# A change to a kernel

A Trainium2 kernel in raw Bass. Each change is traced through the code before it is run; then its result is given, and at the end why.

## The inputs

From the reference program:

~~~python
D_MODEL = 1024
BATCH = 1
SEQ = 512
DEPTH = 1
MEM_LEN = 256
EPS = 1e-6
GLA_HEADS = 4
GLA_DV = D_MODEL // (2 * GLA_HEADS)
GLA_DK = GLA_DV // 2
GLA_LOWRANK = 16
GLA_GATE_NORM = 16.0
GLA_CHUNK = 64
CONV_WIDTH = 4
SB_HEADS = 8
SB_DH = D_MODEL // (2 * SB_HEADS)
SB_BLOCK = 128
GLA_QK_W = GLA_HEADS * GLA_DK
GLA_V_W = GLA_HEADS * GLA_DV
SB_W = SB_HEADS * SB_DH
MIX_W = GLA_V_W + SB_W
CONV_W = 2 * GLA_QK_W + GLA_V_W
IN_COLS = CONV_W + GLA_V_W + GLA_LOWRANK + 3 * SB_W
X_HEADS = 4
X_DH = D_MODEL // X_HEADS
PEER_HEADS = 8
PEER_NKEYS = 128
PEER_N = PEER_NKEYS * PEER_NKEYS
PEER_DKEY = 256
PEER_TOPK = 16
PEER_TOKEN_BLOCK = 128
kernel_name = "hybrid_gla_stickbreak_peer_block"
_drawn_inputs = setup_inputs
def setup_inputs(seed: int = 0) -> dict:
    key = jax.random.key(seed)
    ks = jax.random.split(key, 21)
    f32 = jnp.float32
    def nrm(k, shape, scale):
        return jax.random.normal(k, shape, f32) * scale
    def gain(k, shape):
        return 1.0 + 0.02 * jax.random.normal(k, shape, f32)
    return {
        "x": nrm(ks[0], (BATCH, SEQ, D_MODEL), 1.0),
        "mem": nrm(ks[1], (BATCH, MEM_LEN, D_MODEL), 1.0),
        "mix_norm_g": gain(ks[2], (DEPTH, D_MODEL)),
        "w_in": nrm(ks[3], (DEPTH, D_MODEL, IN_COLS), D_MODEL ** -0.5),
        "gla_conv_w": nrm(ks[4], (DEPTH, CONV_WIDTH, CONV_W), CONV_WIDTH ** -0.5),
        "gla_gate_w": nrm(ks[5], (DEPTH, GLA_LOWRANK, GLA_QK_W), GLA_LOWRANK ** -0.5),
        "gla_gate_b": nrm(ks[6], (DEPTH, GLA_QK_W), 0.1),
        "gla_out_norm_g": gain(ks[7], (DEPTH, GLA_DV)),
        "sb_out_norm_g": gain(ks[8], (DEPTH, SB_W)),
        "w_out": nrm(ks[9], (DEPTH, MIX_W, D_MODEL), MIX_W ** -0.5),
        "xattn_norm_g": gain(ks[10], (DEPTH, D_MODEL)),
        "mem_norm_g": gain(ks[11], (DEPTH, D_MODEL)),
        "w_xq": nrm(ks[12], (DEPTH, D_MODEL, X_HEADS * X_DH), D_MODEL ** -0.5),
        "w_xkv": nrm(ks[13], (DEPTH, D_MODEL, 2 * X_HEADS * X_DH), D_MODEL ** -0.5),
        "w_xo": nrm(ks[14], (DEPTH, X_HEADS * X_DH, D_MODEL), (X_HEADS * X_DH) ** -0.5),
        "ffn_norm_g": gain(ks[15], (DEPTH, D_MODEL)),
        "peer_w_q": nrm(ks[16], (DEPTH, D_MODEL, PEER_HEADS * PEER_DKEY), D_MODEL ** -0.5),
        "peer_sub_keys": nrm(ks[17], (DEPTH, PEER_HEADS, 2, PEER_NKEYS, PEER_DKEY // 2), (PEER_DKEY // 2) ** -0.5),
        "peer_u": nrm(ks[18], (DEPTH, PEER_N, D_MODEL), D_MODEL ** -0.5),
        "peer_v": nrm(ks[19], (DEPTH, PEER_N, D_MODEL), PEER_HEADS ** -0.5),
        "final_norm_g": gain(ks[20], (D_MODEL,)),
    }
def setup_inputs(seed=0):
    import zlib
    import numpy as np
    out = dict(_drawn_inputs(seed))
    spreads = {}
    factors = {'gla_gate_b': 4.031,
     'gla_out_norm_g': 4.199,
     'sb_out_norm_g': 3.213,
     'xattn_norm_g': 8.0,
     'mem_norm_g': 7.178,
     'ffn_norm_g': 21.274,
     'final_norm_g': 8.721}
    for name, (base, spread) in spreads.items():
        noise = np.random.default_rng([zlib.crc32(name.encode()), seed]).standard_normal(out[name].shape)
        drawn = base * np.exp(spread * noise) if base else spread * noise
        out[name] = __import__('jax').numpy.asarray(drawn.astype(out[name].dtype))
    for name, factor in factors.items():
        out[name] = (out[name] * factor).astype(out[name].dtype)
    return out
~~~

## The kernel

This version passes the check below. Parts that the changes do not touch are left out, as marked.

~~~python
from contextlib import ExitStack
import numpy as np
import concourse.bass as bass
from concourse import mybir
F32 = mybir.dt.float32
F32R = mybir.dt.float32r
U32 = mybir.dt.uint32
ALU = mybir.AluOpType
ACT = mybir.ActivationFunctionType
AX = mybir.AxisListType
P = 128
D = 1024
DC = D // P
T = 512
TB = T // P
M = 256
MB = M // P
EPS = 1e-6
GH, GDK, GDV, LOWRANK = 4, 64, 128, 16
# ... lines 20 to 22 left out
SH, SD = 8, 64
XH, XD = 4, 256
PH, NKEYS, TOPK = 8, 128, 16
HP = 2 * PH
SLOTS = PH * TOPK
HALF = T // 2
NEG = -3.0e38
# ... lines 30 to 34 left out
V_MIX, V_XA, V_MEM, V_FFN, V_CONV, V_GATEB, V_GLAG, V_SBG = 0, 8, 16, 24, 32, 64, 66, 67
# ... lines 36 to 38 left out
SOFF = [0, 512, 896, 1152]
SLEN = [512, 384, 256, 128]
STOT = 1280
class Counts:
    def __init__(self):
        self.full = 0
# ... lines 45 to 47 left out
class Groups:
    def __init__(self, counts, plan, banks=8):
        self.banks, self.at, self.value, self.who = banks, {}, [], []
# ... lines 51 to 62 left out
    def bank(self, name):
        return self.at[name] % self.banks
    def full(self, name):
        return self.base + self.at[name] + 1
    def read(self, name):
        n = self.at[name]
        return self.who[n], self.value[n]
# ... lines 70 to 76 stand in the diff
    def sb(stack, name, shape, dt=F32):
        return stack.enter_context(nc.sbuf_tensor(name, shape, dt))
    psum_full = sem("psum_full")
    act_evac = sem("act_evac")
    dve_evac = sem("dve_evac")
    evac = {"act": act_evac, "dve": dve_evac}
    act_chain, dve_chain, pool_chain = sem("act_chain"), sem("dve_chain"), sem("pool_chain")
    tile_loaded = [sem(f"tile_loaded{s}") for s in range(RAW)]
    w_hi_done, w_split = sem("w_tile_hi"), sem("w_tile_split")
    small_loaded = sem("small_loaded")
    stored = sem("stored")
    C = Counts()
    loads = [0]
    steps = {"act": 0, "dve": 0, "pool": 0}
    chains = {"act": act_chain, "dve": dve_chain, "pool": pool_chain}
    def link(eng, who, ins):
        steps[who] += 1
        ins.then_inc(chains[who], 1)
        eng.wait_ge(chains[who], steps[who])
    psum = [top.enter_context(nc.psum_tensor(f"bank{b}", [P, 512], F32)) for b in range(8)]
    iota_t = sb(top, "iota", [P, P])
    slot_t = sb(top, "slot_t", [P, 3, T])
    main = ExitStack()
    const = sb(main, "const", [P, NCONST])
    vec = sb(main, "vec", [P, NVEC])
    act_t = sb(main, "act_t", [P, DC, T])
    ident = const[:, C_ID:C_ID + P]
# ... lines 104 to 106 left out
    iota16 = const[:, C_IOTA16:C_IOTA16 + TOPK]
# ... lines 108 to 132 left out
    def opened(pe, g, name):
        old = g.before(name)
        if old:
            pe.wait_ge(evac[old[0]], old[1])
        return psum[g.bank(name)]
# ... lines 138 to 172 stand in the diff
                        wait_read(act, g, (t, nc_chunks - 4))
                        cols = slice(t * P, (t + 1) * P)
# ... lines 175 to 182 stand in the diff
                link(dve, "dve", nc.vector.tensor_tensor(stat[:, 3, :], stat[:, 2, :], stat[:, 2, :], ALU.mult))
# ... lines 184 to 201 stand in the diff
                        nc.vector.tensor_tensor(
                            dst[:, chunk0 + c:chunk0 + c + 4, t * P:(t + 1) * P],
                            psum[g.bank((t, c))][:].rearrange("p (c t) -> p c t", c=4), gain,
                            ALU.mult).then_inc(dve_evac, 1)
                    if parts and t >= 1:
                        low_part(t - 1)
                if parts:
                    low_part(nt - 1)
            @block.tensor
            def _(pe):
                for t in range(nt):
                    pe.wait_ge(d_scaled, t + 1)
# ... lines 214 to 221 stand in the diff
        nc.tensor.matmul(bank, lhs(1), rhs(0), start=start, stop=False)
        nc.tensor.matmul(bank, lhs(0), rhs(1), start=False, stop=False)
        return nc.tensor.matmul(bank, lhs(0), rhs(0), start=False, stop=stop)
    def projected(pe, g, name, w, tile, x, n):
        bank = opened(pe, g, name)
# ... lines 227 to 231 left out
        bank = opened(pe, g, name)
# ... lines 233 to 239 left out
    zg = sb(dense, "zg", [P, 2, T])
    og = sb(dense, "og", [P, TB, GH * GDV])
    s_q = sb(dense, "s_q", [P, SH // 2, T])
    s_k = sb(dense, "s_k", [P, SH // 2, T])
    s_v = sb(dense, "s_v", [P, TB, SH * SD])
# ... lines 245 to 251 stand in the diff
    gate_w = sb(stage, "gate_w", [LOWRANK, 2 * P])
    low = sb(stage, "low", [LOWRANK, T])
    conv = sb(stage, "conv", [P, 2, T])
    conv_done, conv_silu = sem("conv_done"), sem("conv_silu")
    plan = [("low", "act")] + [(("conv", n), "dve") for n in range(4)] + [("gate0", "act"), ("gate1", "act")]
# ... lines 257 to 266 left out
    with nc.Block() as block:
        @block.sync
        def _(sp):
            sp.dma_start(w_low[:], A["w_low"]).then_inc(small_loaded, 16)
            sp.dma_start(gate_w[:], A["gate_w"]).then_inc(small_loaded, 16)
            load_tiles(sp, 0, 4 * Q_OUT)
# ... lines 273 to 324 left out
        def _(act):
# ... lines 326 to 338 left out
            for t in range(TB):
                act.wait_ge(psum_full, g.full(("og", t)))
                nc.scalar.activation(og[:, t, :], psum[g.bank(("og", t))][:], ACT.Silu).then_inc(act_evac, 1)
            for n in range(4 * Q_SBK, 4 * Q_SBV):
                tile_hi(act, w, n, 0)
            for n in range(4):
                act.wait_ge(psum_full, g.full(("sq", n)))
                nc.scalar.activation(s_q[:, n, :], psum[g.bank(("sq", n))][:], ACT.Identity,
                                     scale=float(SD) ** -0.5).then_inc(act_evac, 1)
# ... lines 348 to 353 stand in the diff
    lv_e = sb(stage, "lv_e", [P, 2, 2 * T])
# ... lines 355 to 370 left out
    S = {n: sem(n) for n in names}
    plan = [(("vt", x), "act") for x in range(GH)]
# ... lines 373 to 381 left out
    with nc.Block() as block:
        @block.sync
        def _(sp):
            sp.dma_start(masks[:], A["masks"]).then_inc(small_loaded, 16)
# ... lines 386 to 529 left out
        def _(pe):
# ... lines 531 to 580 left out
            for x in range(GH):
                bank = opened(pe, g, ("gt", x))
                for t in range(TB):
                    last = nc.tensor.transpose(bank[:, t * P:(t + 1) * P], o_gla[:, t, x * GDV:(x + 1) * GDV], ident)
# ... lines 585 to 684 stand in the diff
                for s in range(TB):
                    piece = buf[:, SOFF[s]:SOFF[s] + P]
# ... lines 687 to 707 stand in the diff
        with nc.Block() as block:
            @block.sync
            def _(sp):
                load_tiles(sp, 4 * q0, 4 * q0 + 8)
            @block.tensor
            def _(pe):
                for t in range(TB):
                    pe.wait_ge(x_split, t + 1)
                    for half in range(2):
                        projected_natural(pe, g, (t, half), w, q0 + half, x, t)
            @block.scalar
            def _(act):
                for t in range(TB):
                    cols = slice(t * P, (t + 1) * P)
                    nc.scalar.activation(x[0][:, :, cols], act_t[:, :, cols], ACT.Identity).then_inc(x_hi_done, 1)
# ... lines 723 to 728 stand in the diff
                    cols = slice(t * P, (t + 1) * P)
                    dve.wait_ge(x_hi_done, t + 1)
                    nc.vector.tensor_tensor(x[1][:, :, cols], act_t[:, :, cols], x[0][:, :, cols].bitcast(F32),
                                            ALU.subtract).then_inc(x_split, 1)
# ... lines 733 to 735 left out
                for t in range(TB):
                    for half in range(2):
                        dve.wait_ge(psum_full, g.full((t, half)))
                        o = h[:, t, 512 * half:512 * half + 512]
# ... lines 740 to 745 stand in the diff
    xq = sb(xa, "xq", [P, DC, T])
    stage = ExitStack()
    mem = sb(stage, "mem", [P, MB, D])
# ... lines 749 to 753 left out
        def _(sp):
            sp.dma_start(mem[:], A["mem"]).then_inc(small_loaded, 16)
            sp.wait_ge(small_loaded, loads[0] + 16)
    loads[0] += 16
    norm_transpose("nmem", mem, MB, D, V_MEM, mem_t, parts=m2)
    plan = [(("k", n), "dve") for n in range(DC)]
# ... lines 760 to 764 left out
    with nc.Block() as block:
        @block.sync
        def _(sp):
            load_tiles(sp, 4 * Q_XK, 4 * Q_XQ)
        @block.tensor
        def _(pe):
            for n in range(DC):
                projected(pe, g, ("k", n), w, 4 * Q_XK + n, m2, M)
            for q in range(2):
                for t in range(MB):
                    projected_natural(pe, g, ("v", q, t), w, Q_XV + q, m2, t)
        @block.scalar
        def _(act):
            for n in range(4 * Q_XK, 4 * Q_XQ):
                tile_hi(act, w, n, 4 * Q_XK)
        @block.vector
        def _(dve):
            for n in range(SPLIT):
                tile_lo(dve, w, 4 * Q_XK + n)
            for n in range(DC):
                dve.wait_ge(psum_full, g.full(("k", n)))
                nc.vector.tensor_copy(xk[:, n, :], psum[g.bank(("k", n))][:, 0:M]).then_inc(dve_evac, 1)
                tile_lo(dve, w, 4 * Q_XV + n)
            for half in range(2):
                for t in range(MB):
                    dve.wait_ge(psum_full, g.full(("v", half, t)))
                    nc.vector.tensor_copy(xv[:, t, 512 * half:512 * half + 512],
                                          psum[g.bank(("v", half, t))][:]).then_inc(dve_evac, 1)
# ... lines 793 to 799 stand in the diff
        tile_last[4 * Q_XQ + n] = g.full(n)
    with nc.Block() as block:
        @block.sync
        def _(sp):
            load_tiles(sp, 4 * Q_XQ, 4 * Q_XO)
        @block.tensor
        def _(pe):
            for n in range(DC):
                projected(pe, g, n, w, 4 * Q_XQ + n, x2, T)
        @block.vector
        def _(dve):
            for n in range(4 * Q_XQ, 4 * Q_XO):
                tile_lo(dve, w, n)
        @block.scalar
        def _(act):
            for n in range(4 * Q_XQ, 4 * Q_XO):
                tile_hi(act, w, n, 4 * Q_XQ)
            for n in range(DC):
                act.wait_ge(psum_full, g.full(n))
                nc.scalar.activation(xq[:, n, :], psum[g.bank(n)][:], ACT.Identity).then_inc(act_evac, 1)
    stage.close()
    stage = ExitStack()
# ... lines 822 to 826 left out
    plan = []
# ... lines 828 to 834 left out
    with nc.Block() as block:
# ... lines 836 to 866 left out
        def _(act):
            for i in range(XH + 1):
                if i < XH:
# ... lines 870 to 872 left out
                    for t in range(TB):
                        b = psum[g.bank(("s", i, t // 2))]
                        ins = nc.scalar.activation(prob[:, i % 2, t, :], b[:, (t % 2) * M:(t % 2 + 1) * M], ACT.Exp,
                                                   bias=xst[:, i, 1, t:t + 1], scale=XSCALE,
                                                   accum_out=xst[:, i, 2, t:t + 1])
# ... lines 878 to 885 left out
        def _(dve):
            for i in range(XH + 1):
                if i < XH:
                    for u in range(2):
                        dve.wait_ge(psum_full, g.full(("s", i, u)))
                        ins = nc.vector.reduce_max(xst[:, i, 0, 2 * u:2 * u + 2],
                                                   psum[g.bank(("s", i, u))][:].rearrange("p (t m) -> p t m", t=2),
                                                   axis=AX.X)
# ... lines 894 to 897 left out
                    nc.vector.tensor_tensor(prob[:, i % 2], prob[:, i % 2],
                                            xst[:, i, 3, :].unsqueeze(2).to_broadcast([P, TB, M]),
                                            ALU.mult).then_inc(x_norm, 1)
                if i >= 1:
                    for c in range(2):
                        dve.wait_ge(psum_full, g.full(("o", i - 1, c)))
                        nc.vector.tensor_copy(act_t[:, 2 * (i - 1) + c, :],
                                              psum[g.bank(("o", i - 1, c))][:]).then_inc(dve_evac, 1)
# ... lines 906 to 929 stand in the diff
    with nc.Block() as block:
        @block.sync
        def _(sp):
            sp.dma_start(keys[:], A["keys"]).then_inc(small_loaded, 16)
            sp.dma_start(h_scratch, h[:]).then_inc(stored, 16)
            for half in range(2):
                sp.dma_start(xf_scratch[:, half], act_t[:, :, half * HALF:(half + 1) * HALF]).then_inc(stored, 16)
            load_tiles(sp, 4 * Q_PQ, NTILES)
            sp.wait_ge(stored, 48)
        @block.tensor
        def _(pe):
            for i in range(HP + 1):
                if i < HP:
                    projected(pe, g, ("q", i), w, 4 * Q_PQ + i, x2, T)
                if i >= 1:
                    if i == 1:
                        pe.wait_ge(small_loaded, loads[0] + 16)
                    wait_read(pe, g, ("q", i - 1))
                    bank = opened(pe, g, ("s", i - 1))
                    for t in range(TB):
# ... lines 950 to 955 stand in the diff
                tile_hi(act, w, 4 * Q_PQ + n, 4 * Q_PQ)
            for i in range(HP + 1):
                if i < HP:
# ... lines 959 to 961 left out
                    nc.scalar.activation(pq[:, i % 2, :], psum[g.bank(("q", i))][:], ACT.Identity).then_inc(act_evac, 1)
                    if i + SPLIT < HP:
                        tile_hi(act, w, 4 * Q_PQ + i + SPLIT, 4 * Q_PQ)
                if i >= 1:
                    act.wait_ge(psum_full, g.full(("s", i - 1)))
                    if i >= 3:
# ... lines 968 to 1096 stand in the diff
    G = sb(peer, "gates", [P, NKEYS, HALF])
    raw = sb(peer, "raw", [P, 4, D])
# ... lines 1099 to 1109 left out
        sem(x) for x in ("u_done", "v_done", "gelu_done", "w_mult", "w_hi_done", "w_ready", "y_read"))
# ... lines 1111 to 1117 left out
        stage = ExitStack()
# ... lines 1119 to 1121 left out
            def _(sp):
                sp.dma_start(x_raw, xf_scratch[:, half]).then_inc(x_loaded, 16)
# ... lines 1124 to 1164 left out
        stage = ExitStack()
# ... lines 1166 to 1305 left out
        hh, sq, gf = raw[:, 0:2], raw[:, 2], raw[:, 3]
# ... lines 1307 to 1309 left out
            def _(sp):
                sp.dma_start(hh, h_scratch[:, 2 * half:2 * half + 2, :]).then_inc(f_h, 16)
                sp.dma_start(gf, A["final_g"].partition_broadcast(P)).then_inc(f_g, 16)
                sp.wait_ge(f_sq, 2 * half + 2)
                sp.dma_start(out[:, 2 * half:2 * half + 2, :], hh).then_inc(stored, 16)
                sp.wait_ge(stored, 16 * (half + 4))
# ... lines 1316 to 1336 left out
            def _(act):
                act.wait_ge(y_read, half + 1)
                for t in range(2):
                    nc.scalar.activation(sq, hh[:, t, :], ACT.Square, accum_out=st[:, 0, t:t + 1]).then_inc(f_ss, 1)
                    act.wait_ge(f_ss, 4 * half + t + 1)
                act.wait_ge(f_ss, 4 * half + 3)
                nc.scalar.activation(st[:, 2, :], st[:, 1, :], ACT.Sqrt).then_inc(f_ss, 1)
# ... lines 1344 to 1392 left out
    A = {k: nc.dram_tensor("in_" + k, v.shape, mybir.dt.from_np(v.dtype), kind="ExternalInput").ap()
         for k, v in arrays.items()}
# ... lines 1395 to 1398 left out
~~~

## The check

Each version is built for the chip and then run in the instruction-level simulator with its race detector on. The run must end, and the outputs must be finite and agree with the reference within bounds. A version can fail by a data race, a semaphore race, a deadlock, NaN or inf, wrong values, a read of memory that it has not written, or a refusal by the build. The simulator fills memory that was never written with NaN and refuses most reads of bytes that still belong to an earlier tile.

## Change 1, to the kernel above

~~~diff
--- before.py
+++ after.py
@@ -70,7 +70,7 @@
     def before(self, name):
         n = self.at[name] - self.banks
         return None if n < 0 else (self.who[n], self.value[n])
-def layer(nc, A, out):
+def layer(nc, A, out, stop_after=None, probe=None):
     top = ExitStack()
     def sem(name):
         return top.enter_context(nc.semaphore(name))
@@ -138,35 +138,46 @@
     def wait_read(eng, g, name):
         who, value = g.read(name)
         eng.wait_ge(evac[who], value)
+    x_block = [sem(f"x_block{t}") for t in range(TB)]
+    ssq = sb(main, "ssq", [P, TB])
     with nc.Block() as block:
         @block.sync
         def _(sp):
-            sp.dma_start(h[:], A["x"]).then_inc(small_loaded, 16)
+            for t in range(TB):
+                sp.dma_start(h[:, t], A["x"][:, t]).then_inc(x_block[t], 16)
             sp.dma_start(const[:], A["const"]).then_inc(small_loaded, 16)
             sp.dma_start(iota_t[:], A["iota"]).then_inc(small_loaded, 16)
             sp.dma_start(vec[:], A["vec"]).then_inc(small_loaded, 16)
             for n in range(RAW):
                 load_tile(sp, n)
-            sp.wait_ge(small_loaded, 64)
-    loads[0] = 64
-    def norm_transpose(name, src, nt, width, gain_at, dst, chunk0=0, parts=None):
+            sp.wait_ge(small_loaded, 48)
+    loads[0] = 48
+    def rsqrt_mean(dve, stack, name, var, n):
+        pass
+    def norm_transpose(name, src, nt, width, gain_at, dst, chunk0=0, parts=None, summed=None, loaded=None):
         nc_chunks = width // P
         stack = ExitStack()
         sq = sb(stack, name + "_sq", [P, width])
         stat = sb(stack, name + "_stat", [P, 5, nt])
-        xs = sb(stack, name + "_xs", [P, nt, width])
+        diag = sb(stack, name + "_diag", [P, nt, P])
+        total = stat[:, 0, :] if summed is None else summed
         a_sum, a_sqrt, d_scaled = sem(name + "_sum"), sem(name + "_sqrt"), sem(name + "_scaled")
         a_hi, d_lo = sem(name + "_hi_done"), sem(name + "_lo_done")
         plan = [((t, c), "dve") for t in range(nt) for c in range(0, nc_chunks, 4)]
         g = Groups(C, plan)
+        sums = nt if summed is None else 0
         with nc.Block() as block:
             @block.scalar
             def _(act):
-                for t in range(nt):
-                    nc.scalar.activation(sq[:], src[:, t, :], ACT.Square,
-                                         accum_out=stat[:, 0, t:t + 1]).then_inc(a_sum, 1)
-                    act.wait_ge(a_sum, t + 1)
-                act.wait_ge(a_sum, nt + 1)
+                if summed is None:
+                    for t in range(nt):
+                        if loaded:
+                            act.wait_ge(loaded[t], 16)
+                        if t:
+                            act.wait_ge(a_sum, t)
+                        nc.scalar.activation(sq[:], src[:, t, :], ACT.Square,
+                                             accum_out=stat[:, 0, t:t + 1]).then_inc(a_sum, 1)
+                act.wait_ge(a_sum, sums + 1)
                 nc.scalar.activation(stat[:, 2, :], stat[:, 1, :], ACT.Sqrt).then_inc(a_sqrt, 1)
                 if parts:
                     for t in range(nt):
@@ -175,8 +186,9 @@
                         nc.scalar.activation(parts[0][:, :, cols], dst[:, :, cols], ACT.Identity).then_inc(a_hi, 1)
             @block.vector
             def _(dve):
-                dve.wait_ge(a_sum, nt)
-                nc.vector.tensor_scalar(stat[:, 1, :], stat[:, 0, :], 1.0 / width, EPS, ALU.mult,
+                if sums:
+                    dve.wait_ge(a_sum, sums)
+                nc.vector.tensor_scalar(stat[:, 1, :], total, 1.0 / width, EPS, ALU.mult,
                                         ALU.add).then_inc(a_sum, 1)
                 dve.wait_ge(a_sqrt, 1)
                 link(dve, "dve", nc.vector.reciprocal(stat[:, 2, :], stat[:, 2, :]))
@@ -184,18 +196,15 @@
                 link(dve, "dve", nc.vector.tensor_tensor(stat[:, 3, :], stat[:, 3, :], stat[:, 1, :], ALU.mult))
                 link(dve, "dve", nc.vector.tensor_scalar(stat[:, 3, :], stat[:, 3, :], -0.5, 1.5, ALU.mult, ALU.add))
                 link(dve, "dve", nc.vector.tensor_tensor(stat[:, 4, :], stat[:, 3, :], stat[:, 2, :], ALU.mult))
-                def scale(t):
-                    nc.vector.tensor_scalar(xs[:, t, :], src[:, t, :], stat[:, 4, t:t + 1], None,
+                for t in range(nt):
+                    nc.vector.tensor_scalar(diag[:, t, :], ident, stat[:, 4, t:t + 1], None,
                                             ALU.mult).then_inc(d_scaled, 1)
                 def low_part(t):
                     cols = slice(t * P, (t + 1) * P)
                     dve.wait_ge(a_hi, t + 1)
                     nc.vector.tensor_tensor(parts[1][:, :, cols], dst[:, :, cols], parts[0][:, :, cols].bitcast(F32),
                                             ALU.subtract).then_inc(d_lo, 1)
-                scale(0)
                 for t in range(nt):
-                    if t + 1 < nt:
-                        scale(t + 1)
                     for c in range(0, nc_chunks, 4):
                         dve.wait_ge(psum_full, g.full((t, c)))
                         gain = vec[:, gain_at + c:gain_at + c + 4].unsqueeze(2).to_broadcast([P, 4, P])
@@ -214,8 +223,9 @@
                     for c in range(0, nc_chunks, 4):
                         bank = opened(pe, g, (t, c))
                         for k in range(4):
-                            last = nc.tensor.transpose(bank[:, k * P:(k + 1) * P],
-                                                       xs[:, t, (c + k) * P:(c + k + 1) * P], ident)
+                            last = nc.tensor.matmul(bank[:, k * P:(k + 1) * P],
+                                                    src[:, t, (c + k) * P:(c + k + 1) * P], diag[:, t, :],
+                                                    start=True, stop=True)
                         last.then_inc(psum_full, 1)
         stack.close()
     def three(bank, lhs, rhs, start, stop):
@@ -245,7 +255,7 @@
     mixer = dense
     stage = ExitStack()
     x2 = pair(stage, "xn", [P, DC, T])
-    norm_transpose("nx", h, TB, D, V_MIX, act_t, parts=x2)
+    norm_transpose("nx", h, TB, D, V_MIX, act_t, parts=x2, loaded=x_block)
     w = pair(stage, "w_in", [P, SPLIT, DC, P])
     qkv = act_t
     w_low = sb(stage, "w_low", [P, DC, LOWRANK])
@@ -348,6 +358,8 @@
                 tile_hi(act, w, 4 * Q_SBV + n, 0)
     loads[0] += 32
     stage.close()
+    if probe:
+        probe("proj", dict(qkv=qkv, zg=zg, og=og, s_q=s_q, s_k=s_k, s_v=s_v))
     stage = ExitStack()
     masks = sb(stage, "masks", [P, len(LEVELS) + 1, P], U32)
     cum = sb(stage, "cum", [P, 2, TB, P])
@@ -585,100 +597,101 @@
                 last.then_inc(psum_full, 1)
     loads[0] += 16
     stage.close()
+    if probe:
+        probe("gla", dict(act_t=act_t))
     stage = ExitStack()
-    zb = sb(stage, "zb", [P, 3, STOT])
-    sp_ = sb(stage, "sp", [P, 2, STOT])
-    wb = sb(stage, "wb", [P, 2, STOT])
+    ZR, PR, WR, LC, LP = 4, 3, 2, 2, 3
+    zb = sb(stage, "zb", [P, ZR, STOT])
+    sp_ = sb(stage, "sp", [P, PR, STOT])
+    wb = sb(stage, "wb", [P, WR, STOT])
     o_sb = sb(stage, "o_sb", [P, TB, SH * SD])
     s_names = ["sb_ln", "sb_sp", "sb_spm", "sb_arg", "sb_w", "sb_wm"]
     S = {n: sem(n) for n in s_names}
     plan = []
-    for i in range(SH + 2):
+    for i in range(SH + LP):
         if i < SH:
-            plan += [(("z", i, s), "act") for s in range(TB)]
-        if 1 <= i <= SH:
-            plan += [(("c", i - 1, s), "dve") for s in range(TB)]
-        if i >= 2:
-            plan += [(("pv", i - 2), "act")]
+            plan += [(("z", i, s), "dve") for s in range(TB)]
+        if LC <= i < SH + LC:
+            plan += [(("c", i - LC, s), "dve") for s in range(TB)]
+        if i >= LP:
+            plan += [(("pv", i - LP), "act")]
     g = Groups(C, plan)
     with nc.Block() as block:
         @block.tensor
         def _(pe):
-            for i in range(SH + 2):
+            for i in range(SH + LP):
                 if i < SH:
                     x, r = i // 2, slice(SD * (i % 2), SD * (i % 2) + SD)
                     for s in range(TB):
                         bank = opened(pe, g, ("z", i, s))
                         nc.tensor.matmul(bank[:, 0:SLEN[s]], s_k[r, x, s * P:(s + 1) * P], s_q[r, x, s * P:T],
                                          start=True, stop=True).then_inc(psum_full, 1)
-                if 1 <= i <= SH:
-                    n = i - 1
+                if LC <= i < SH + LC:
+                    n = i - LC
                     pe.wait_ge(S["sb_spm"], n + 1)
                     for s in range(TB):
                         bank = opened(pe, g, ("c", n, s))
                         for s2 in range(s, TB):
                             last = nc.tensor.matmul(bank[:, (s2 - s) * P:SLEN[s]], tri if s2 == s else ones,
-                                                    sp_[:, n % 2, SOFF[s2]:SOFF[s2] + SLEN[s2]],
+                                                    sp_[:, n % PR, SOFF[s2]:SOFF[s2] + SLEN[s2]],
                                                     start=(s2 == s), stop=(s2 == TB - 1))
                         last.then_inc(psum_full, 1)
-                if i >= 2:
-                    n = i - 2
+                if i >= LP:
+                    n = i - LP
                     pe.wait_ge(S["sb_wm"], n + 1)
                     bank = opened(pe, g, ("pv", n))
                     for t in range(TB):
                         for s in range(t + 1):
                             at = SOFF[s] + (t - s) * P
-                            last = nc.tensor.matmul(bank[:, t * SD:(t + 1) * SD], wb[:, n % 2, at:at + P],
+                            last = nc.tensor.matmul(bank[:, t * SD:(t + 1) * SD], wb[:, n % WR, at:at + P],
                                                     s_v[:, s, n * SD:(n + 1) * SD], start=(s == 0), stop=(s == t))
                     last.then_inc(psum_full, 1)
         @block.scalar
         def _(act):
-            for i in range(SH + 2):
+            for i in range(SH + LP):
                 if i < SH:
-                    if i >= 3:
-                        act.wait_ge(S["sb_arg"], i - 2)
-                    for s in range(TB):
-                        act.wait_ge(psum_full, g.full(("z", i, s)))
-                        nc.scalar.activation(zb[:, i % 3, SOFF[s]:SOFF[s] + SLEN[s]],
-                                             psum[g.bank(("z", i, s))][:, 0:SLEN[s]],
-                                             ACT.Identity).then_inc(act_evac, 1)
                     wait_read(act, g, ("z", i, TB - 1))
-                    if i >= 2:
-                        act.wait_ge(psum_full, g.full(("c", i - 2, TB - 1)))
-                    t = sp_[:, i % 2, :]
-                    link(act, "act", nc.scalar.activation(t, zb[:, i % 3, :], ACT.Abs))
+                    if i >= PR:
+                        act.wait_ge(psum_full, g.full(("c", i - PR, TB - 1)))
+                    t = sp_[:, i % PR, :]
+                    link(act, "act", nc.scalar.activation(t, zb[:, i % ZR, :], ACT.Abs))
                     link(act, "act", nc.scalar.activation(t, t, ACT.Exp, scale=-1.0))
                     nc.scalar.activation(t, t, ACT.Ln, bias=1.0).then_inc(S["sb_ln"], 1)
-                if 1 <= i <= SH:
-                    n = i - 1
+                if LC <= i < SH + LC:
+                    n = i - LC
                     act.wait_ge(S["sb_arg"], n + 1)
-                    nc.scalar.activation(wb[:, n % 2, :], wb[:, n % 2, :], ACT.Exp).then_inc(S["sb_w"], 1)
-                if i >= 2:
-                    n = i - 2
+                    nc.scalar.activation(wb[:, n % WR, :], wb[:, n % WR, :], ACT.Exp).then_inc(S["sb_w"], 1)
+                if i >= LP:
+                    n = i - LP
                     act.wait_ge(psum_full, g.full(("pv", n)))
                     nc.scalar.activation(o_sb[:, :, n * SD:(n + 1) * SD],
                                          psum[g.bank(("pv", n))][:, 0:TB * SD].rearrange("p (t d) -> p t d", t=TB),
                                          ACT.Identity).then_inc(act_evac, 1)
         @block.vector
         def _(dve):
-            for i in range(SH + 1):
+            for i in range(SH + LC):
                 if i < SH:
-                    dve.wait_ge(S["sb_ln"], i + 1)
-                    nc.vector.scalar_tensor_tensor(out=sp_[:, i % 2, :], in0=zb[:, i % 3, :], scalar=0.0,
-                                                   in1=sp_[:, i % 2, :], op0=ALU.max,
-                                                   op1=ALU.add).then_inc(S["sb_sp"], 1)
-                if i >= 1:
-                    n = i - 1
-                    if n >= 2:
-                        dve.wait_ge(psum_full, g.full(("pv", n - 2)))
+                    for s in range(TB):
+                        dve.wait_ge(psum_full, g.full(("z", i, s)))
+                        nc.vector.tensor_copy(zb[:, i % ZR, SOFF[s]:SOFF[s] + SLEN[s]],
+                                              psum[g.bank(("z", i, s))][:, 0:SLEN[s]]).then_inc(dve_evac, 1)
+                if i >= LC:
+                    n = i - LC
+                    if n >= WR:
+                        dve.wait_ge(psum_full, g.full(("pv", n - WR)))
                     for s in range(TB):
                         o = slice(SOFF[s], SOFF[s] + SLEN[s])
                         dve.wait_ge(psum_full, g.full(("c", n, s)))
-                        nc.vector.tensor_tensor(wb[:, n % 2, o], zb[:, n % 3, o],
+                        nc.vector.tensor_tensor(wb[:, n % WR, o], zb[:, n % ZR, o],
                                                 psum[g.bank(("c", n, s))][:, 0:SLEN[s]],
                                                 ALU.subtract).then_inc(dve_evac, 1)
                     dve.wait_ge(dve_evac, g.read(("c", n, TB - 1))[1])
                     nc.vector.engine_nop().then_inc(S["sb_arg"], 1)
+                if i < SH:
+                    dve.wait_ge(S["sb_ln"], i + 1)
+                    nc.vector.scalar_tensor_tensor(out=sp_[:, i % PR, :], in0=zb[:, i % ZR, :], scalar=0.0,
+                                                   in1=sp_[:, i % PR, :], op0=ALU.max,
+                                                   op1=ALU.add).then_inc(S["sb_sp"], 1)
         @block.gpsimd
         def _(pool):
             def strict(buf, done):
@@ -687,21 +700,24 @@
                     last = nc.gpsimd.affine_select(out=piece, in_=piece, compare_op=ALU.is_gt, fill=0.0, base=0,
                                                    pattern=[[1, P]], channel_multiplier=-1)
                 last.then_inc(done, 1)
-            for i in range(SH + 1):
+            for i in range(SH + LC):
+                if i >= LC:
+                    pool.wait_ge(S["sb_w"], i - LC + 1)
+                    strict(wb[:, (i - LC) % WR, :], S["sb_wm"])
                 if i < SH:
                     pool.wait_ge(S["sb_sp"], i + 1)
-                    strict(sp_[:, i % 2, :], S["sb_spm"])
-                if i >= 1:
-                    pool.wait_ge(S["sb_w"], i)
-                    strict(wb[:, (i - 1) % 2, :], S["sb_wm"])
+                    strict(sp_[:, i % PR, :], S["sb_spm"])
     norm_transpose("nsb", o_sb, TB, SH * SD, V_SBG, act_t, GH * GDV // P)
     stage.close()
     mixer.close()
+    if probe:
+        probe("sb", dict(act_t=act_t))
     def add_projection(name, q0):
         stage = ExitStack()
         x = pair(stage, name + "_x", [P, DC, T])
         w = pair(stage, name + "_w", [P, SPLIT, DC, P])
         x_hi_done, x_split = sem(name + "_x_hi"), sem(name + "_x_split")
+        squares, squared = sb(stage, name + "_sq", [P, D]), sem(name + "_squared")
         g = Groups(C, [((t, half), "dve") for t in range(TB) for half in range(2)])
         for n in range(8):
             tile_last[4 * q0 + n] = g.full((TB - 1, n // 4))
@@ -723,6 +739,11 @@
                     if t < 2:
                         for n in range(4 * t, 4 * t + 4):
                             tile_hi(act, w, 4 * q0 + n, 4 * q0)
+                for t in range(TB):
+                    wait_read(act, g, (t, 1))
+                    if t:
+                        act.wait_ge(squared, t)
+                    nc.scalar.activation(squares[:], h[:, t, :], ACT.Square, accum_out=ssq[:, t:t + 1]).then_inc(squared, 1)
             @block.vector
             def _(dve):
                 for t in range(TB):
@@ -740,6 +761,8 @@
                         nc.vector.tensor_tensor(o, o, psum[g.bank((t, half))][:], ALU.add).then_inc(dve_evac, 1)
         stage.close()
     add_projection("wout", Q_OUT)
+    if probe:
+        probe("h1", dict(h=h))
     xa = ExitStack()
     xk = sb(xa, "xk", [P, DC, M])
     xv = sb(xa, "xv", [P, MB, D])
@@ -793,7 +816,7 @@
     stage.close()
     stage = ExitStack()
     x2 = pair(stage, "xh", [P, DC, T])
-    norm_transpose("nxa", h, TB, D, V_XA, act_t, parts=x2)
+    norm_transpose("nxa", h, TB, D, V_XA, act_t, parts=x2, summed=ssq[:])
     w = pair(stage, "w_xq", [P, SPLIT, DC, P])
     g = Groups(C, [(n, "act") for n in range(DC)])
     for n in range(8):
@@ -906,24 +929,41 @@
     stage.close()
     xa.close()
     add_projection("xo", Q_XO)
-    route = ExitStack()
-    top_v = sb(route, "top_v", [P, TB, HP, TOPK])
-    top_i = sb(route, "top_i", [P, TB, HP, TOPK], U32)
+    if probe:
+        probe("h2", dict(h=h))
     stage = ExitStack()
     x2 = pair(stage, "xf", [P, DC, T])
-    norm_transpose("nffn", h, TB, D, V_FFN, act_t, parts=x2)
+    norm_transpose("nffn", h, TB, D, V_FFN, act_t, parts=x2, summed=ssq[:])
     w = pair(stage, "w_pq", [P, SPLIT, DC, P])
+    ROWS, RW = 10, 8
+    NC = ROWS * RW
+    HS = TB * TOPK
     keys = sb(stage, "keys", [P, HP, NKEYS])
     pq = sb(stage, "pq", [P, 2, T])
     ps = sb(stage, "ps", [P, 2, TB, NKEYS])
     pw = sb(stage, "pw", [P, TB, NKEYS])
-    r_top = sem("r_top")
+    top_v = sb(stage, "top_v", [P, 2, TB, TOPK])
+    top_i = sb(stage, "top_i", [P, 2, TB, TOPK], U32)
+    cand = sb(stage, "cand", [P, TB, NC])
+    cw = sb(stage, "cw", [P, TB, NC])
+    best = sb(stage, "best", [P, TB, TOPK])
+    pos = sb(stage, "pos", [P, TB, TOPK], U32)
+    posx = sb(stage, "posx", [P, 2, HS], U32)
+    posf = sb(stage, "posf", [P, 2, HS])
+    extra = sb(stage, "extra", [P, 3, HS])
+    rank = sb(stage, "rank", [P, 2, HS])
+    idxf = sb(stage, "idxf", [P, 2, TB, TOPK])
+    picked = sb(stage, "picked", [P, 2, HS, TOPK])
+    triple = sb(stage, "triple", [P, TB, 3, SLOTS])
+    gs = sb(stage, "gs", [P, 2, TB * PH])
+    r_top, r_diff, r_exp, r_triple = (sem(x) for x in ("r_top", "r_diff", "r_exp", "r_triple"))
     plan = []
     for i in range(HP + 1):
         if i < HP:
             plan += [(("q", i), "act")]
         if i >= 1:
             plan += [(("s", i - 1), "act")]
+    plan += [(("t", t), "act") for t in range(TB)]
     g = Groups(C, plan)
     for n in range(HP):
         tile_last[4 * Q_PQ + n] = g.full(("q", n))
@@ -950,6 +990,12 @@
                         last = nc.tensor.matmul(bank[:, t * P:(t + 1) * P], pq[:, (i - 1) % 2, t * P:(t + 1) * P],
                                                 keys[:, i - 1, :], start=True, stop=True)
                     last.then_inc(psum_full, 1)
+            pe.wait_ge(r_triple, 1)
+            for t in range(TB):
+                bank = opened(pe, g, ("t", t))
+                for s in range(3):
+                    last = nc.tensor.transpose(bank[:, s * P:(s + 1) * P], triple[:, t, s, :], ident)
+                last.then_inc(psum_full, 1)
         @block.scalar
         def _(act):
             for n in range(SPLIT):
@@ -968,129 +1014,101 @@
                         act.wait_ge(r_top, i - 2)
                     nc.scalar.activation(ps[:, (i - 1) % 2], psum[g.bank(("s", i - 1))][:].rearrange(
                         "p (t n) -> p t n", t=TB), ACT.Identity).then_inc(act_evac, 1)
+            act.wait_ge(r_diff, PH)
+            nc.scalar.activation(triple[:, :, 2, :], triple[:, :, 2, :], ACT.Exp).then_inc(r_exp, 1)
+            for t in range(TB):
+                act.wait_ge(psum_full, g.full(("t", t)))
+                nc.scalar.activation(slot_t[:, :, t * P:(t + 1) * P],
+                                     psum[g.bank(("t", t))][:, 0:3 * P].rearrange("p (s t) -> p s t", s=3),
+                                     ACT.Identity).then_inc(act_evac, 1)
         @block.vector
         def _(dve):
+            def top(i):
+                wait_read(dve, g, ("s", i))
+                v, n = top_v[:, i % 2], top_i[:, i % 2]
+                for t in range(TB):
+                    ins = nc.vector.max(v[:, t, 0:8], ps[:, i % 2, t, :])
+                link(dve, "dve", ins)
+                for t in range(TB):
+                    nc.vector.max_index(n[:, t, 0:8], v[:, t, 0:8], ps[:, i % 2, t, :])
+                    ins = nc.vector.match_replace(pw[:, t, :], v[:, t, 0:8], ps[:, i % 2, t, :], NEG)
+                link(dve, "dve", ins)
+                for t in range(TB):
+                    ins = nc.vector.max(v[:, t, 8:16], pw[:, t, :])
+                link(dve, "dve", ins)
+                for t in range(TB):
+                    ins = nc.vector.max_index(n[:, t, 8:16], v[:, t, 8:16], pw[:, t, :])
+                ins.then_inc(r_top, 1)
+                dve.wait_ge(r_top, i + 1)
+            def combine(x):
+                va, vb = top_v[:, 0], top_v[:, 1]
+                c4 = cand[:].rearrange("p t (r c) -> p t r c", c=RW)
+                nc.vector.tensor_tensor(cand[:, :, 0:2 * RW], va[:, :, 0:1].to_broadcast([P, TB, 2 * RW]), vb, ALU.add)
+                nc.vector.tensor_tensor(c4[:, :, 2:9, :], va[:, :, 1:8].unsqueeze(3).to_broadcast([P, TB, 7, RW]),
+                                        vb[:, :, 0:RW].unsqueeze(2).to_broadcast([P, TB, 7, RW]), ALU.add)
+                link(dve, "dve", nc.vector.tensor_tensor(c4[:, :, 9, :], va[:, :, 8:16],
+                                                         vb[:, :, 0:1].to_broadcast([P, TB, RW]), ALU.add))
+                for t in range(TB):
+                    ins = nc.vector.max(best[:, t, 0:8], cand[:, t, :])
+                link(dve, "dve", ins)
+                for t in range(TB):
+                    nc.vector.max_index(pos[:, t, 0:8], best[:, t, 0:8], cand[:, t, :])
+                    ins = nc.vector.match_replace(cw[:, t, :], best[:, t, 0:8], cand[:, t, :], NEG)
+                link(dve, "dve", ins)
+                for t in range(TB):
+                    ins = nc.vector.max(best[:, t, 8:16], cw[:, t, :])
+                link(dve, "dve", ins)
+                for t in range(TB):
+                    ins = nc.vector.max_index(pos[:, t, 8:16], best[:, t, 8:16], cw[:, t, :])
+                link(dve, "dve", ins)
+                nc.vector.tensor_tensor(triple[:, :, 2, x * TOPK:(x + 1) * TOPK], best[:],
+                                        best[:, :, 0:1].to_broadcast([P, TB, TOPK]), ALU.subtract).then_inc(r_diff, 1)
+                nc.vector.tensor_copy(idxf[:], top_i[:])
+                pf = pos[:].rearrange("p t k -> p (t k)")
+                nc.vector.tensor_scalar(posx[:, 0, :], pf, 3, None, ALU.logical_shift_right)
+                link(dve, "dve", nc.vector.tensor_scalar(posx[:, 1, :], pf, RW - 1, None, ALU.bitwise_and))
+                link(dve, "dve", nc.vector.tensor_copy(posf[:], posx[:]))
+                row, col = posf[:, 0, :], posf[:, 1, :]
+                end, shift, moved = extra[:, 0, :], extra[:, 1, :], extra[:, 2, :]
+                a, b = rank[:, 0, :], rank[:, 1, :]
+                nc.vector.tensor_scalar(end, row, float(ROWS - 1), None, ALU.is_equal)
+                nc.vector.tensor_scalar(shift, row, 1.0, float(RW), ALU.is_equal, ALU.mult)
+                link(dve, "dve", nc.vector.tensor_scalar(a, row, -1.0, 0.0, ALU.add, ALU.max))
+                link(dve, "dve", nc.vector.tensor_tensor(moved, end, col, ALU.mult))
+                nc.vector.tensor_tensor(a, a, moved, ALU.add)
+                link(dve, "dve", nc.vector.tensor_tensor(b, col, moved, ALU.subtract))
+                link(dve, "dve", nc.vector.tensor_tensor(b, b, shift, ALU.add))
+                link(dve, "dve", nc.vector.tensor_tensor(
+                    picked[:], rank[:].unsqueeze(3).to_broadcast([P, 2, HS, TOPK]),
+                    iota16.unsqueeze(1).unsqueeze(1).to_broadcast([P, 2, HS, TOPK]), ALU.is_equal))
+                pick = picked[:].rearrange("p s (t k) a -> p (s t) k a", k=TOPK)
+                link(dve, "dve", nc.vector.tensor_tensor(
+                    pick, pick, idxf[:].rearrange("p s t a -> p (s t) a").unsqueeze(2).to_broadcast(
+                        [P, 2 * TB, TOPK, TOPK]), ALU.mult))
+                for s in range(2):
+                    ins = nc.vector.reduce_sum(triple[:, :, s, x * TOPK:(x + 1) * TOPK],
+                                               picked[:, s].rearrange("p (t k) a -> p t k a", k=TOPK), axis=AX.X)
+                link(dve, "dve", ins)
             for n in range(SPLIT):
                 tile_lo(dve, w, 4 * Q_PQ + n)
             for i in range(HP):
                 if i + SPLIT < HP:
                     tile_lo(dve, w, 4 * Q_PQ + i + SPLIT)
-                wait_read(dve, g, ("s", i))
-                for t in range(TB):
-                    ins = nc.vector.max(top_v[:, t, i, 0:8], ps[:, i % 2, t, :])
-                link(dve, "dve", ins)
-                for t in range(TB):
-                    nc.vector.max_index(top_i[:, t, i, 0:8], top_v[:, t, i, 0:8], ps[:, i % 2, t, :])
-                    ins = nc.vector.match_replace(pw[:, t, :], top_v[:, t, i, 0:8], ps[:, i % 2, t, :], NEG)
-                link(dve, "dve", ins)
-                for t in range(TB):
-                    ins = nc.vector.max(top_v[:, t, i, 8:16], pw[:, t, :])
-                link(dve, "dve", ins)
-                for t in range(TB):
-                    ins = nc.vector.max_index(top_i[:, t, i, 8:16], top_v[:, t, i, 8:16], pw[:, t, :])
-                ins.then_inc(r_top, 1)
-                dve.wait_ge(r_top, i + 1)
+                top(i)
+                if i % 2:
+                    combine(i // 2)
+            dve.wait_ge(r_exp, 1)
+            gate = triple[:, :, 2, :].rearrange("p t (x k) -> p t x k", k=TOPK)
+            gs4 = lambda n: gs[:, n, :].rearrange("p (t x) -> p t x", x=PH)
+            link(dve, "dve", nc.vector.reduce_sum(gs4(0), gate, axis=AX.X))
+            link(dve, "dve", nc.vector.reciprocal(gs[:, 1, :], gs[:, 0, :]))
+            nc.vector.tensor_tensor(gate, gate, gs4(1).unsqueeze(3).to_broadcast([P, TB, PH, TOPK]),
+                                    ALU.mult).then_inc(r_triple, 1)
     loads[0] += 16
     stage.close()
-    stage = ExitStack()
-    ROWS, RW = 10, 8
-    NC = ROWS * RW
-    cand = sb(stage, "cand", [P, PH, NC])
-    cw = sb(stage, "cw", [P, PH, NC])
-    best = sb(stage, "best", [P, PH, TOPK])
-    pos = sb(stage, "pos", [P, PH, TOPK], U32)
-    posx = sb(stage, "posx", [P, 2, SLOTS], U32)
-    posf = sb(stage, "posf", [P, 2, SLOTS])
-    last_row = sb(stage, "last_row", [P, 3, SLOTS])
-    rank = sb(stage, "rank", [P, 2, SLOTS])
-    picked = sb(stage, "picked", [P, 2, SLOTS, TOPK])
-    idxf = sb(stage, "idxf", [P, HP, TOPK])
-    triple = sb(stage, "triple", [P, 2, 3, SLOTS])
-    gs = sb(stage, "gs", [P, 2, PH])
-    r_diff, r_exp, r_triple = sem("r_diff"), sem("r_exp"), sem("r_triple")
-    g = Groups(C, [(t, "act") for t in range(TB)])
-    with nc.Block() as block:
-        @block.vector
-        def _(dve):
-            for t in range(TB):
-                if t >= 2:
-                    dve.wait_ge(psum_full, g.full(t - 2))
-                tv = top_v[:, t].rearrange("p (x s) k -> p x s k", s=2)
-                c4 = cand[:].rearrange("p x (r c) -> p x r c", c=RW)
-                va, vb = tv[:, :, 0, :], tv[:, :, 1, :]
-                nc.vector.tensor_tensor(cand[:, :, 0:2 * RW], va[:, :, 0:1].to_broadcast([P, PH, 2 * RW]), vb, ALU.add)
-                nc.vector.tensor_tensor(c4[:, :, 2:9, :], va[:, :, 1:8].unsqueeze(3).to_broadcast([P, PH, 7, RW]),
-                                        vb[:, :, 0:RW].unsqueeze(2).to_broadcast([P, PH, 7, RW]), ALU.add)
-                link(dve, "dve", nc.vector.tensor_tensor(c4[:, :, 9, :], va[:, :, 8:16],
-                                                         vb[:, :, 0:1].to_broadcast([P, PH, RW]), ALU.add))
-                for x in range(PH):
-                    ins = nc.vector.max(best[:, x, 0:8], cand[:, x, :])
-                link(dve, "dve", ins)
-                for x in range(PH):
-                    nc.vector.max_index(pos[:, x, 0:8], best[:, x, 0:8], cand[:, x, :])
-                    ins = nc.vector.match_replace(cw[:, x, :], best[:, x, 0:8], cand[:, x, :], NEG)
-                link(dve, "dve", ins)
-                for x in range(PH):
-                    ins = nc.vector.max(best[:, x, 8:16], cw[:, x, :])
-                link(dve, "dve", ins)
-                for x in range(PH):
-                    ins = nc.vector.max_index(pos[:, x, 8:16], best[:, x, 8:16], cw[:, x, :])
-                link(dve, "dve", ins)
-                gate = triple[:, t % 2, 2, :].rearrange("p (x k) -> p x k", k=TOPK)
-                nc.vector.tensor_tensor(gate, best[:], best[:, :, 0:1].to_broadcast([P, PH, TOPK]),
-                                        ALU.subtract).then_inc(r_diff, 1)
-                pf = pos[:].rearrange("p x k -> p (x k)")
-                nc.vector.tensor_scalar(posx[:, 0, :], pf, 3, None, ALU.logical_shift_right)
-                link(dve, "dve", nc.vector.tensor_scalar(posx[:, 1, :], pf, RW - 1, None, ALU.bitwise_and))
-                nc.vector.tensor_copy(idxf[:], top_i[:, t])
-                link(dve, "dve", nc.vector.tensor_copy(posf[:], posx[:]))
-                row, col, end, shift = posf[:, 0, :], posf[:, 1, :], last_row[:, 0, :], last_row[:, 1, :]
-                nc.vector.tensor_scalar(end, row, float(ROWS - 1), None, ALU.is_equal)
-                nc.vector.tensor_scalar(shift, row, 1.0, float(RW), ALU.is_equal, ALU.mult)
-                link(dve, "dve", nc.vector.tensor_scalar(rank[:, 0, :], row, -1.0, 0.0, ALU.add, ALU.max))
-                link(dve, "dve", nc.vector.tensor_tensor(last_row[:, 2, :], end, col, ALU.mult))
-                nc.vector.tensor_tensor(rank[:, 0, :], rank[:, 0, :], last_row[:, 2, :], ALU.add)
-                link(dve, "dve", nc.vector.tensor_tensor(rank[:, 1, :], col, last_row[:, 2, :], ALU.subtract))
-                link(dve, "dve", nc.vector.tensor_tensor(rank[:, 1, :], rank[:, 1, :], shift, ALU.add))
-                for s in range(2):
-                    ins = nc.vector.tensor_tensor(picked[:, s], rank[:, s, :].unsqueeze(2).to_broadcast([P, SLOTS, TOPK]),
-                                                  iota16.unsqueeze(1).to_broadcast([P, SLOTS, TOPK]), ALU.is_equal)
-                link(dve, "dve", ins)
-                for s in range(2):
-                    idx = idxf[:].rearrange("p (x s) a -> p x s a", s=2)[:, :, s, :].unsqueeze(2)
-                    pick = picked[:, s].rearrange("p (x k) a -> p x k a", k=TOPK)
-                    ins = nc.vector.tensor_tensor(pick, pick, idx.to_broadcast([P, PH, TOPK, TOPK]), ALU.mult)
-                link(dve, "dve", ins)
-                for s in range(2):
-                    ins = nc.vector.reduce_sum(triple[:, t % 2, s, :], picked[:, s], axis=AX.X)
-                link(dve, "dve", ins)
-                dve.wait_ge(r_exp, t + 1)
-                link(dve, "dve", nc.vector.reduce_sum(gs[:, 0, :], gate, axis=AX.X))
-                link(dve, "dve", nc.vector.reciprocal(gs[:, 1, :], gs[:, 0, :]))
-                nc.vector.tensor_tensor(gate, gate, gs[:, 1, :].unsqueeze(2).to_broadcast([P, PH, TOPK]),
-                                        ALU.mult).then_inc(r_triple, 1)
-                dve.wait_ge(r_triple, t + 1)
-        @block.scalar
-        def _(act):
-            for t in range(TB):
-                act.wait_ge(r_diff, t + 1)
-                gate = triple[:, t % 2, 2, :]
-                nc.scalar.activation(gate, gate, ACT.Exp).then_inc(r_exp, 1)
-                act.wait_ge(psum_full, g.full(t))
-                nc.scalar.activation(slot_t[:, :, t * P:(t + 1) * P],
-                                     psum[g.bank(t)][:, 0:3 * P].rearrange("p (s t) -> p s t", s=3),
-                                     ACT.Identity).then_inc(act_evac, 1)
-        @block.tensor
-        def _(pe):
-            for t in range(TB):
-                pe.wait_ge(r_triple, t + 1)
-                bank = opened(pe, g, t)
-                for s in range(3):
-                    last = nc.tensor.transpose(bank[:, s * P:(s + 1) * P], triple[:, t % 2, s, :], ident)
-                last.then_inc(psum_full, 1)
-    stage.close()
-    route.close()
     main.close()
+    if probe:
+        probe("slot", dict(slot_t=slot_t))
     peer = ExitStack()
     NB = 4
     NT, HOT = 8, 4
~~~

### Trace

**Step 1. The hunks in order.**
- `layer` gains `stop_after`, `probe`; the probe calls are all under `if probe:`.
- The first block loads `h` in four DMAs on `x_block[t]`. `small_loaded` drops from 64 to 48, and `ssq` [P,4] joins `main`.
- `norm_transpose` gets `summed` and `loaded`. `xs` goes, `diag` [P,nt,P] comes, and the PE does a matmul of `src` with `diag`.
- "nx" passes `loaded=x_block`.
- In the stick-breaking block, rings are ZR=4, PR=3, WR=2 and lags LC=2, LP=3. DVE evacuates `z`, and DVE and Pool orders change.
- `add_projection` gains `squares`, `squared` and a Square into `ssq`. "nxa" and "nffn" use `summed=ssq[:]`.
- The routing block takes in the candidate stage: `top_v`/`top_i` become two-deep, `combine(x)` runs per head, and `triple` [P,4,3,128] and banks `("t", t)` are new.

**Step 2. Is `h` loaded before each reader in "nx"?** The first block no longer waits for x. ACT waits `loaded[t], 16` before Square t, and each semaphore has one DMA. DVE waits `a_sum` 4 and then writes `diag`. PE, which now reads `h` itself, waits `d_scaled` t+1. That chain puts all four loads before PE's first read. `const` and `vec` are covered by `small_loaded` 48 = 3×16, and `loads[0] = 48` agrees.

**Step 3. `a_sum` values.** With own sums and nt=4, ACT waits 1, 2, 3 before trips 1 to 3, so writes of `sq` are ordered; DVE waits 4 and raises it to 5; ACT waits 5. With `summed`, `sums=0`, DVE raises it to 1 and ACT waits 1. DVE's increment cannot meet an earlier ACT wait, because it follows the fourth Square.

**Step 4. The diagonal matmul.** It computes lhsT.T @ rhs: out[f, t'] = sum over tokens of src[tok, f]·diag[tok, t'], which is the scaled transpose. Operands are SBUF fp32 [128,128], output is 128 columns of one bank. Four `start=True` matmuls share a bank. The Trainium skill's PSUM page says a first matmul clears written-bits over the whole bank but not data; nothing accumulates later, so the slices stand. All four `diag` writes follow the linked `stat[:, 4, :]`.

**Step 5. `ssq`.** ACT's `wait_read(act, g, (t, 1))` waits for DVE's second half of row block t; DVE is FIFO, so the first half is in as well. `squares` is protected by `squared` ≥ t. Could ACT block its own producers? All eight `tile_hi` calls and all x-hi parts precede this loop. Nothing writes `h` between either `add_projection` and its norm, so the sums are current. The norms read `ssq` a block later, as they read `h`.

**Step 6. Stick-breaking banks.** Index order: z(0) 0–3, z(1) 4–7, z(2) 8–11, c(0) 12–15, z(3) 16–19, c(1) 20–23, pv(0) 24. DVE evacuates z(i), then c(i-2), in plan order; ACT has only pv. For i=5 (start 34): z(5,0..2) reuse z(4,1..3); z(5,3) at 37 reuses 29 = c(2,0); c(3,0..2) reuse c(2,1..3); c(3,3) at 41 reuses 33 = pv(1); pv(2) at 42 reuses 34 = z(5,0). Tail: c(6) is 61–64 and reuses z(7,1..3) and c(5,0); pv(7) is 71 and reuses 63 = c(6,2). Every earlier user is evacuated in a preceding trip, or earlier in the same trip.

**Step 7. Can the new order deadlock?** Trip i on DVE: z(i) needs PE z(i); c(i-2) needs PE trip i and pv(i-4) from PE trip i-1; the last operation needs `sb_ln` i+1. ACT trip i needs z(i) evacuated and c(i-3), PE trip i-1; `sb_ln` comes before its wait on `sb_arg`. PE c(i-2) needs `sb_spm` i-1, from Pool trip i-2, fed by DVE trip i-2. PE pv(i-3) needs `sb_wm` i-2, from Pool trip i-1, which needs ACT's Exp of trip i-1 and DVE's `sb_arg` of trip i-1. Pool trip i waits `sb_w` i-1 from ACT trip i, which rests on DVE's c(i-2), earlier than the last operation on DVE. All edges go backward or forward within a trip; trips 8 to 10 only drop z. No cycle.

**Step 8. Ring reuse.** `zb[i % 4]` overwrites i-4: its subtract was in DVE trip i-2, whose completion DVE waits for; Abs of i-4 precedes `sb_ln` i-3, already waited. `sp_[i % 3]`: ACT waits for c(i-3,3), the last reader. `wb[n % 2]`: DVE waits for pv(n-2). DVE reads its own `zb` copies in the `scalar_tensor_tensor`: is there a completion wait? Yes: ACT waited on z(i,3) before raising `sb_ln`, which DVE waits for. A lag of 2 with four `zb` slots keeps n live until used.

**Step 9. Routing order.** `top(i)` writes slot i%2; `combine(x)` follows the odd call, so both halves hold head x. `dve.wait_ge(r_top, i + 1)` finishes `top_i`. ACT's `ps` overwrite waits `r_top` i-2. `idxf` and `posx[:, 0]` are followed by a linked later DVE instruction before use. `end` and `shift` precede the linked `a`. `cand`, `best` and `pos` are rewritten only after linked readers; `best`'s subtraction also precedes several links.

**Step 10. Routing values and shapes.** HS=64, `pf` [P,64], `picked` [P,2,64,16], `pick` [P,8,16,16] (step s 1024 = 4×256, so (s t) merges). Each operand has at most three free dimensions. Rows: 1 gives a=0, b=col+8; 2–8 give a=row-1; 9 gives a=8+col, b=0, matching the three `cand` writes. Columns x·16+k of `triple` match the former slot order. All 128 columns of s=0,1 and of the gate are written for each t.

**Step 11. Ending of routing.** `r_diff` reaches 8, ACT exponentiates once, DVE waits `r_exp` 1, normalises, raises `r_triple`; PE then transposes. ACT has evacuated s(15) before waiting on `r_diff`, so DVE is not starved. The `t` entries use ACT, in plan order.

**Step 12. Space.** SPLIT, RAW and NCONST are left out, so totals cannot be formed. Routing's new candidate buffers add about 21 KiB while 8 KiB of `route` goes. Beside `x2`, `w` and `main`, routing holds roughly 39 KiB; the first projection holds at least 36 KiB of `dense` plus about 7.5 KiB with the same `x2` and `w`. Routing is the smaller. Stick-breaking has no `x2` or `w`.

**Step 13. Weighing.** No fault was found. The riskiest new access is DVE's reuse of `zb[i % ZR]` against ACT's Abs, closed by `dve.wait_ge(S["sb_ln"], i + 1)`. The left-out tile helpers and the size constants leave a small doubt. The forecast is that the version passes.

Verdict before the run: it passes the check (chance of passing: 88 in 100).

### Result

The version passed the check.

## Why change 1 passed

A near version failed with a data race:

~~~text
RaceCondition: Single-core race (core 0)
READ(pos) without proper synchronization with prior op WRITE(pos) which is DVE instruction #512, but this READ is only synchronized with DVE instructions through #511.
Prior Instruction I-5073 : DVE MaxIndex wait:S[dve_chain]>=77 out=[dt.uint32@pos_set+8:[[64, 128], [1, 8]]] in=[dt.float32@best_set+8:[[64, 128], [1, 8]], dt.float32@cw_set:[[320, 128], [1, 80]]] 
[cut]
~~~

From that version to this one:

~~~diff
--- before.py
+++ after.py
@@ -1061,4 +1061,5 @@
                 for t in range(TB):
                     ins = nc.vector.max_index(pos[:, t, 8:16], best[:, t, 8:16], cw[:, t, :])
+                link(dve, "dve", ins)
                 nc.vector.tensor_tensor(triple[:, :, 2, x * TOPK:(x + 1) * TOPK], best[:],
                                         best[:, :, 0:1].to_broadcast([P, TB, TOPK]), ALU.subtract).then_inc(r_diff, 1)
~~~

A place where this rewrite can break, as the near version shows, is the read of `pos` in `combine`. The four calls `nc.vector.max_index(pos[:, t, 8:16], best[:, t, 8:16], cw[:, t, :])` write it, and `nc.vector.tensor_scalar(posx[:, 0, :], pf, 3, None, ALU.logical_shift_right)` is the first to read it. The line `link(dve, "dve", ins)` after the loop makes DVE wait for the last of the four.

The near version lacks only that line. Its message names the write, `pos_set+8` by a MaxIndex waiting on `dve_chain` >= 77. Offset 8 is the t = 0 call. The READ is ordered only through #511, and the write is #512. The reader is cut; it is likely the shift. The subtraction in between does not touch `pos`.

The rule comes from the message: DVE issue order does not order a DVE read behind a DVE write. The Trainium skill's VectorE page agrees that the pipeline drain does not make a same-engine read-after-write safe. That page also reports that one intervening DVE op removed the staleness measured; two stand between the last write and the shift, so harm on a chip is not shown. No chip run is given.

The removed routing block carried the same `link` after its second `max_index`.

The trace in hindsight. The forecast was right. Step 9 came nearest: it follows `idxf`, `posx` and the rewriting of `pos`, but never states that `pos` is read behind a link on `max_index`, the order that the near run shows to matter. Step 13 names `zb` as the riskiest access; its closing line holds.

Step 7 is false in "trips 8 to 10 only drop z". Those trips also drop the Abs chain and the `scalar_tensor_tensor`. With SH + LC = 10, the DVE and Pool loops end at trip 9, so trip 10 has no c either. The remaining waits still run to an earlier trip or forward within one.

Step 12 rested on left-out sizes; the pass settles that the build fits. Its 21 and 39 KiB recount correctly.

To carry over. When a block of dependent DVE instructions is moved or rewritten, check for each buffer that a wait on the completion of the writer or of a later DVE instruction, or an explicit drain, stands between its last write and its first read, even on the same engine and even when unrelated instructions lie between.
